# A change to a kernel

A Trainium2 kernel in Tile for eight cores. Each change is traced through the code before it is run; then its result is given, and at the end why.

## The inputs

From the reference program:

~~~python
D_MODEL = 1024
BATCH = 1
SEQ = 256
DEPTH = 2
CHUNK = 64
D_MIX = D_MODEL
N_SUB = 3
EPS = 1e-6
D_FF = ((8 * D_MODEL // 3 + 127) // 128) * 128
M_HEADS = 4
M_DQK = D_MODEL // 16
M_DV = D_MODEL // 8
M_WIDTH = M_HEADS * M_DV
GATE_CAP = 15.0
CONV_WIDTH = D_MODEL // 4
CONV_K = 3
A_HEADS = 4
A_KV_HEADS = 2
A_GROUP = A_HEADS // A_KV_HEADS
A_DH = D_MODEL // 16
A_WIDTH = A_HEADS * A_DH
WINDOW = 128
WIN_CHUNKS = WINDOW // CHUNK
N_BUCKETS = 32
MAX_DISTANCE = 128
SPLIT_SIZES = (M_HEADS * M_DQK, M_HEADS * M_DQK, M_WIDTH, M_HEADS, M_HEADS, M_WIDTH,
               CONV_WIDTH, CONV_WIDTH, CONV_WIDTH,
               A_HEADS * A_DH, A_KV_HEADS * A_DH, A_KV_HEADS * A_DH)
P_IN = sum(SPLIT_SIZES)
kernel_name = 'hybrid_mlstm_conv_swa_block'
_drawn_inputs = setup_float32
def setup_float32(seed: int = 0) -> dict:
    key = jax.random.key(0)
    ks = jax.random.split(key, 18)
    f32 = jnp.float32
    D = D_MODEL
    def nrm(k, shape, scale):
        return jax.random.normal(k, shape, f32) * scale
    return {
        'x': nrm(ks[0], (BATCH, SEQ, D), 1.0),
        'c': nrm(ks[1], (BATCH, D), 1.0),
        'ada_w': nrm(ks[2], (DEPTH, D, N_SUB * 3 * D), 0.5 * D ** -0.5),
        'ada_b': nrm(ks[3], (DEPTH, N_SUB * 3 * D), 0.01),
        'norm_pre': 1.0 + nrm(ks[4], (DEPTH, N_SUB, D), 0.05),
        'norm_post': 1.0 + nrm(ks[5], (DEPTH, N_SUB, D), 0.05),
        'ffn_w_gate': nrm(ks[6], (DEPTH, 2, D, D_FF), D ** -0.5),
        'ffn_w_up': nrm(ks[7], (DEPTH, 2, D, D_FF), D ** -0.5),
        'ffn_w_down': nrm(ks[8], (DEPTH, 2, D_FF, D), D_FF ** -0.5),
        'w_in': nrm(ks[9], (DEPTH, D, P_IN), D ** -0.5),
        'mlstm_igate_bias': nrm(ks[10], (DEPTH, M_HEADS), 0.1),
        'mlstm_fgate_bias': jnp.linspace(3.0, 6.0, M_HEADS, dtype=f32)[None, :]
                            + nrm(ks[11], (DEPTH, M_HEADS), 0.1),
        'mlstm_head_norm': 1.0 + nrm(ks[12], (DEPTH, M_WIDTH), 0.05),
        'conv_w': nrm(ks[13], (DEPTH, CONV_K, CONV_WIDTH), CONV_K ** -0.5),
        'attn_sinks': nrm(ks[14], (DEPTH, A_HEADS), 0.5),
        'rel_bias_table': nrm(ks[15], (N_BUCKETS, A_HEADS), 0.5),
        'w_out': nrm(ks[16], (DEPTH, D_MIX, D), D_MIX ** -0.5),
    }
def setup_float32(seed=0):
    import zlib
    import numpy as np
    out = dict(_drawn_inputs(seed))
    spreads = {}
    factors = {'mlstm_igate_bias': 64.0, 'attn_sinks': 8.0}
    for name, (base, spread) in spreads.items():
        noise = np.random.default_rng([zlib.crc32(name.encode()), seed]).standard_normal(out[name].shape)
        drawn = base * np.exp(spread * noise) if base else spread * noise
        out[name] = jnp.asarray(drawn.astype(out[name].dtype))
    for name, factor in factors.items():
        out[name] = (out[name] * factor).astype(out[name].dtype)
    return out
def setup_inputs():
    return {k: jnp.asarray(v).astype(jnp.bfloat16) for k, v in setup_float32(0).items()}
~~~

## The kernel

This version passes the check below. Parts that the changes do not touch are left out, as marked.

~~~python
import ml_dtypes
import numpy as np
import concourse.bass as bass
from concourse import mybir
BF = mybir.dt.bfloat16
F32 = mybir.dt.float32
I32 = mybir.dt.int32
A = mybir.AluOpType
AF = mybir.ActivationFunctionType
AX = mybir.AxisListType
RG = [list(range(8))]
EPS = 1e-6
NB = 2
T = 128
DFF = 2816
FS = DFF // 8
# ... lines 17 to 31 left out
def _consts():
    ident = np.eye(128, dtype=np.float32)
# ... lines 34 to 37 left out
    kc, qc = j // 64 - 2, i // 64
# ... lines 39 to 42 left out
def kernel(tc, ins, outs):
    nc = tc.nc
    V, S, PE, SP, G = nc.vector, nc.scalar, nc.tensor, nc.sync, nc.gpsimd
# ... lines 46 to 49 left out
    with ExitStack() as es:
        cst = es.enter_context(tc.sbuf_pool(name="cst", bufs=1))
        wk = es.enter_context(tc.sbuf_pool(name="wk", bufs=2))
# ... lines 53 to 56 left out
        def bank(tag, bufs, dt=F32):
            return psp.tile([128, 512 if dt == F32 else 1024], dt, name="ps_" + tag, tag=tag, bufs=bufs)
        def pa():
            return bank("A", 3)
        def pb():
            return bank("B", 2)
# ... lines 63 to 66 left out
        ident, trim, am = kcst[:, 0:128], kcst[:, 128:256], kcst[:, 256:512]
        ohb = cst.tile([32, 384], BF, name="ohb")
        ones = cst.tile([128, 128], BF, name="ones")
        o1024 = cst.tile([128, 128], BF, name="o1024")
        o128 = cst.tile([128, 128], BF, name="o128")
        onesf = cst.tile([128, 128], F32, name="onesf")
        kc = cst.tile([128, 2], F32, name="kc")
# ... lines 74 to 94 left out
        vr2 = cst.tile([72, 128], BF, name="vr2")
# ... lines 96 to 102 left out
        for s in range(4):
            wg.append(cst.tile([128, 8, FS], BF, name=f"wg{s}"))
            wu.append(cst.tile([128, 8, FS], BF, name=f"wu{s}"))
            wd.append(cst.tile([128, 3, 1024], BF, name=f"wd{s}"))
# ... lines 107 to 116 left out
        wo = [cst.tile([128, 1024], BF, name=f"wo{l}") for l in range(2)]
# ... lines 118 to 146 left out
        S.dma_start(out=kcst[:], in_=nc.inline_tensor(k_cst, name="k_cst")[:, :])
# ... lines 148 to 150 left out
        S.dma_start(out=vr1[0:72], in_=ins["ada_b"][0].rearrange("(k p) -> k p", p=128))
        S.dma_start(out=vr0[0:48], in_=ins["norm_pre"].rearrange("l s (k p) -> (l s k) p", p=128))
        S.dma_start(out=vr0[48:96], in_=ins["norm_post"].rearrange("l s (k p) -> (l s k) p", p=128))
        gs_b = cst.tile([128, 3, 8], BF, name="gs_b")
        gb = cst.tile([128, 2, 2], F32, name="gb")
        sk = cst.tile([128, 2, 2], F32, name="sk")
        nsk = cst.tile([128, 2, 2], F32, name="nsk")
# ... lines 158 to 171 left out
        def loads2():
            load_ada(0, 2)
            bias_back()
            load_ffn(1)
        def loads3():
            SP.dma_start(out=vr2[:], in_=ins["ada_b"][1].rearrange("(k p) -> k p", p=128))
            load_ada(1, 0)
            load_ffn(2)
            load_ada(1, 1)
            load_win(1)
            load_ada(1, 2)
            load_ffn(3)
# ... lines 184 to 187 left out
        def sigmoid(o, x, scale=-1.0):
# ... lines 189 to 192 left out
        pt = bank("T", 1, BF)
# ... lines 194 to 200 left out
        vc3 = cst.tile([128, 8], F32, name="vc3")
        vc2 = cst.tile([128, 72], F32, name="vc2")
        def vtrans(vc, vr, n):
            p = bank("T", 1, BF)
            PE.transpose(p[:, 0:n], vr[0:n], ident[0:n, 0:n])
            V.tensor_copy(vc[:, 0:n], p[:, 0:n])
# ... lines 207 to 209 left out
        def exchange(*xs_):
            outs_ = [x[0] for x in xs_]
            with tc.collective(replica_groups=RG, shared_outs=outs_, sems=len(xs_)) as cc:
                incs = []
                for (dst, src, kind), r in zip(xs_, cc.sems):
                    pat = {"repeat": "R p f -> S p R f"} if kind == "ag" else {"rearrange": "R p S f -> S p R f"}
                    incs.append(cc.remote_dma_broadcast_einops(dst, src, remote_sem=r, **pat))
                for (dst, src, kind), r, inc in zip(xs_, cc.sems, incs):
                    cc.wait_inc(r, inc, acquire=[dst])
        msg = {}
        def mods_mm(s):
            l, i = divmod(s, 3)
            pm = bank("T", 1)
            for q in range(3):
                for k in range(8):
                    PE.matmul(pm[:, q:q + 1], lhsT=adw[l][:, i, k, q * 128:q * 128 + 128], rhs=cT[:, k:k + 1], start=k == 0, stop=k == 7)
            ms = wk.tile([128, 3], F32, name="ms")
            V.tensor_copy(ms[:], pm[:, 0:3])
            mg = wk.tile([128, 8, 3], F32, name="mg")
            msg[s] = mg
            return (mg[:], ms[:], "ag")
        def mods_post(s):
            l, i = divmod(s, 3)
            vb = (vc1, vc2)[l]
            mm = wk.tile([128, 8, 3], F32, name="mm")
            V.tensor_tensor(mm[:], msg[s][:], vb[:, 24 * i:24 * i + 24].rearrange("p (r f) -> p r f", f=3), op=A.add)
            m = mm[:].rearrange("p r f -> p (r f)")
            V.scalar_tensor_tensor(av[:, s], m[:, 8:16], 1.0, vc0[:, 8 * s:8 * s + 8], op0=A.add, op1=A.mult)
            V.tensor_copy(bv[:, s], m[:, 0:8])
            V.scalar_tensor_tensor(cv[:, s], m[:, 16:24], 1.0, vc0[:, 48 + 8 * s:56 + 8 * s], op0=A.add, op1=A.mult)
# ... lines 240 to 259 left out
        def t816(nm, dt=F32):
            return wk.tile([128, 8, 16], dt, name=nm)
        def new_h(b):
            hsh[b] = wk.tile([128, 8, 16], BF, name=f"hsh{b}")
        def apply_h(b, s, xa, r):
            u = t816("hu")
            V.tensor_tensor(u[:], xa[:], tk(r[:]), op=A.mult)
            V.tensor_tensor(hsh[b][:], u[:], bk(bv[:, s]), op=A.add)
        ysrc = [None] * NB
        class Steps:
            def __init__(self, d):
                self.d = d
            def __call__(self, *names):
                for n in names:
                    if n in self.d:
                        self.d[n]()
        ALL = "total sq1 cy st1 ln1 ex1 tt x sq2 xa st2 ln2 ex2 u h".split()
        def P2(b, s, yr):
            st = {}
            def total():
                py = bank("Y", 2)
                for r in range(8):
                    PE.matmul(py[:, 0:128], lhsT=ident, rhs=yr[:, r], start=r == 0, stop=r == 7)
                st["py"] = py[:, 0:128].rearrange("p (k t) -> p k t", k=8)
                st["ps"] = bank("Y", 2)
            def stat():
                st["p"] = stats(st["sq"], st["ps"])
            def ln(nm):
                st["r"] = wk.tile([128, 16], F32, name="rs" + nm)
                S.activation(st["r"][:], st["p"][:, 0:16], AF.Ln, bias=kc[:, 0:1])
            def ex():
                S.activation(st["r"][:], st["r"][:], AF.Exp, scale=-0.5)
            def xa():
                st["xa"] = t816("xa")
                V.tensor_tensor(st["xa"][:], xT[b][:], bk(av[:, s + 1]), op=A.mult)
            def sqa():
                st["sq"] = sqr(st["py"], "a")
            def cy():
                st["cy"] = t816("cy")
                V.tensor_tensor(st["cy"][:], st["py"], bk(cv[:, s]), op=A.mult)
            def sqb():
                st["sq"] = sqr(xT[b][:], "b")
            def hu():
                st["u"] = t816("hu")
                V.tensor_tensor(st["u"][:], st["xa"][:], tk(st["r"][:]), op=A.mult)
            def hb():
                V.tensor_tensor(hsh[b][:], st["u"][:], bk(bv[:, s + 1]), op=A.add)
            def tt():
                st["tt"] = t816("tt")
                V.tensor_tensor(st["tt"][:], st["cy"][:], tk(st["r"][:]), op=A.mult)
            def xadd():
                V.tensor_tensor(xT[b][:], xT[b][:], st["tt"][:], op=A.add)
            d = dict(total=total, sq1=sqa, cy=cy, st1=stat, ln1=lambda: ln("a"), ex1=ex, tt=tt, x=xadd)
            if s < 5:
                d.update(sq2=sqb, xa=xa, st2=stat, ln2=lambda: ln("b"), ex2=ex, u=hu, h=hb)
            return Steps(d)
        def warm(n):
            p = bank("T", 1)
            for _ in range(n):
                PE.matmul(p[:, 0:512], lhsT=ident, rhs=kcst[:], start=True, stop=True)
        def down(b, wt, rhs):
            ys = wk.tile([128, 8, 8, 16], BF, name=f"ys{b}", bufs=1)
            ps = [pb(), pb()]
            for hb in range(2):
                for jj in range(4):
                    fb = hb * 4 + jj
                    PE.matmul(ps[hb][:, jj * 128:jj * 128 + 128], lhsT=wt(fb), rhs=rhs, start=True, stop=True)
                evac(ys, ps, hb)
            ysrc[b] = ys[:].rearrange("p s j i -> p s (j i)")
        def hblk(hT, k):
            return hT[:, :, k * 16:k * 16 + 16]
        def ffn1(b, s, f, hT, z):
            act = wk.tile([128, 3, 128], BF, name="act")
            g01, gu2, u01 = pa(), pa(), pa()
            def mm(o_, w, j):
                o, n = FBLK[j]
                for k in range(8):
                    PE.matmul(o_[0:n], lhsT=w[:, k, o:o + n], rhs=hblk(hT, k), start=k == 0, stop=k == 7)
            gc = wk.tile([128, 384], F32, name="gc")
            sg = wk.tile([128, 384], F32, name="sg")
            c01, c2 = (slice(0, 128), slice(0, 256)), (slice(0, 96), slice(256, 384))
            actf = act[:].rearrange("p j t -> p (j t)")
            def sig(c, i):
                if i == 0:
                    S.activation(sg[c], gc[c], AF.Exp, scale=-1.0)
                elif i == 1:
                    S.activation(sg[c], sg[c], AF.Ln, bias=1.0)
                else:
                    S.activation(sg[c], sg[c], AF.Exp, scale=-1.0)
            mm(g01[:, 0:128], wg[f], 0)
            mm(g01[:, 128:256], wg[f], 1)
            V.tensor_scalar(gc[c01], g01[c01], -80.0, None, op0=A.max)
            z("total", "sq1", "cy")
            mm(gu2[:, 0:128], wg[f], 2)
            sig(c01, 0)
            V.tensor_scalar(gc[c2], gu2[0:96, 0:128], -80.0, None, op0=A.max)
            sig(c01, 1)
            z("st1", "ln1")
            mm(u01[:, 0:128], wu[f], 0)
            sig(c01, 2)
            z("ex1")
            sig(c2, 0)
            V.tensor_tensor(gc[c01], gc[c01], sg[c01], op=A.mult)
            mm(u01[:, 128:256], wu[f], 1)
            sig(c2, 1)
            z("tt")
            sig(c2, 2)
            mm(gu2[:, 128:256], wu[f], 2)
            V.tensor_tensor(actf[c01], gc[c01], u01[c01], op=A.mult)
            z("x", "sq2")
            V.tensor_tensor(gc[c2], gc[c2], sg[c2], op=A.mult)
            z("xa")
            V.tensor_tensor(actf[c2], gc[c2], gu2[0:96, 128:256], op=A.mult)
            ys = wk.tile([128, 8, 8, 16], BF, name=f"ys{b}", bufs=1)
            ps = [pb(), pb()]
            def dn(hb, k):
                n = FBLK[k][1]
                for jj in range(4):
                    fb = hb * 4 + jj
                    PE.matmul(ps[hb][:, jj * 128:jj * 128 + 128], lhsT=wd[f][0:n, k, fb * 128:fb * 128 + 128], rhs=act[0:n, k], start=k == 0 and jj == 0, stop=k == 2, skip_group_check=True)
            dn(0, 0)
            dn(0, 1)
            z("st2", "ln2", "ex2", "u", "h")
            dn(1, 0)
            dn(0, 2)
            evac(ys, ps, 0)
            dn(1, 1)
            dn(1, 2)
            evac(ys, ps, 1)
            ysrc[b] = ys[:].rearrange("p s j i -> p s (j i)")
        def evac(ys, ps, hb):
            for eng, j0, j1 in (((S, 0, 4),), ((V, 0, 2), (S, 2, 4)))[hb]:
                dst = ys[:, :, hb * 4 + j0:hb * 4 + j1, :].rearrange("p s j i -> p j s i")
                src = ps[hb][:, j0 * 128:j1 * 128].rearrange("p (j s i) -> p j s i", j=j1 - j0, s=8)
                (S.copy if eng is S else V.tensor_copy)(dst, src)
        wrep = [cst.tile([128, 2, 8, 128], BF, name=f"wrep{l}") for l in range(2)]
        kT = [cst.tile([64, 256], BF, name=f"kT{l}") for l in range(2)]
        vv = [cst.tile([128, 2, 128], BF, name=f"vv{l}") for l in range(2)]
        Gc = [cst.tile([128, 256], F32, name=f"Gc{l}") for l in range(2)]
        Mx = [cst.tile([128, 256], F32, name=f"Mx{l}") for l in range(2)]
        acol = [cst.tile([128, 2], F32, name=f"acol{l}") for l in range(2)]
        uc = [cst.tile([128, 258], F32, name=f"uc{l}") for l in range(2)]
        akT = [cst.tile([128, 256], BF, name=f"akT{l}") for l in range(2)]
        vz = [cst.tile([128, 2, 192], BF, name=f"vz{l}") for l in range(2)]
        bias = cst.tile([128, 2, 256], F32, name="bias")
        for l in range(2):
            G.memset(uc[l][:, 0:2], 0.0)
            G.memset(vz[l][:], 0.0)
        bbs = []
        def bias_out():
            tb2 = cst.tile([32, 2], BF, name="tb2")
            V.tensor_copy(tb2[:], tb_[:, bass.ds(g2 * 2, 2)])
            for h in range(2):
                p = bank("T", 1)
                PE.matmul(p[:, 0:384], lhsT=tb2[:, h:h + 1].to_broadcast([32, 128]), rhs=ohb[:], start=True, stop=True)
                rb = wk.tile([128, 384], BF, name="rb")
                V.tensor_copy(rb[:], p[:, 0:384])
                SP.dma_start(out=drp[h], in_=rb[:])
        def bias_back():
            for h in range(2):
                bb = wk.tile([128, 256], BF, name="bb")
                SP.dma_start(out=bb[:], in_=bass.AP(drp, h * 128 * 384 + 127, [[383, 128], [1, 256]]))
                bbs.append(bb)
        def mixer_setup():
            for l in range(2):
                V.tensor_copy(gb[:, l, 0:1], gs_b[:, 0, bass.ds(h4 + 4 * l, 1)])
                V.tensor_copy(gb[:, l, 1:2], gs_b[:, 1, bass.ds(h4 + 4 * l, 1)])
                V.tensor_copy(sk[:, l], gs_b[:, 2, bass.ds(g2 * 2 + 4 * l, 2)])
            V.tensor_scalar(nsk[:], sk[:], -1.0, None, op0=A.mult)
            vtrans(vc3, vr3, 8)
        def make_wrep(l):
            for q in range(2):
                G.tensor_copy(wrep[l][:, q], w8[l][:, :, bass.ds(h4 + 4 * q, 1)].to_broadcast([128, 8, 128]))
# ... lines 433 to 611 stand in the diff
        for k in range(8):
            PE.transpose(px[:, k * 32:k * 32 + 32], xs[:, k * 128:k * 128 + 128], ident[0:32, 0:32])
        for b in range(NB):
            V.tensor_copy(xT[b][:], px[:, 0:256].rearrange("p (k b t) -> p k b t", k=8, b=2)[:, :, b])
        vtrans(vc1, vr1, 72)
        vtrans(vc0, vr0, 96)
        for q in (48, 64, 72, 88):
            V.tensor_scalar(vc0[:, q:q + 8], vc0[:, q:q + 8], 0.5, None, op0=A.mult)
        sqs = [sqr(xT[b][:], "b") for b in range(NB)]
        sts = [stats(q) for q in sqs]
        rss = [rsq(p, "b") for p in sts]
        loads1()
        mods_post(0)
        hT = [None, None]
        def new_hT(b):
            hT[b] = wk.tile([128, 8, 128], BF, name=f"hT{b}", tag=f"rx{b}")
            return (hT[b][:], hsh[b][:].rearrange("p k t -> p (k t)"), "ag")
        for b in range(NB):
            new_h(b)
            xa = t816("xa")
            V.tensor_tensor(xa[:], xT[b][:], bk(av[:, 0]), op=A.mult)
# ... lines 633 to 677 stand in the diff
            pt = bank("A", 3, BF)
            for k in range(8):
                PE.transpose(pt[0:16, k * 128:k * 128 + 128], xb[:, k], ident)
            xt = wk.tile([16, 1024], BF, name="xt", bufs=1)
            V.tensor_copy(xt[:, 0:512], pt[0:16, 0:512])
            S.copy(xt[:, 512:1024], pt[0:16, 512:1024])
            og = adw[b][0:16].rearrange("p a k f -> p (a k f)")[:, 0:8192].rearrange("p (r f) -> p r f", r=8)
            return og, (og, xt[:], "ag")
        def out_dst(b, og):
            SP.dma_start(out=out[0, b * 128:b * 128 + 128].rearrange("(r i) f -> i r f", i=16), in_=og)
        yr = wk.tile([128, 8, 128], BF, name="yr1", tag="rx1")
        xg0, ex0 = out_src(0)
        exchange((yr[:], ysrc[1], "a2a"), ex0)
        P2(1, 5, yr)(*ALL)
        out_dst(0, xg0)
        xg1, ex1 = out_src(1)
        exchange(ex1)
        out_dst(1, xg1)
~~~

## The check

Each version is built for the chip and then run in the instruction-level simulator with its race detector on. The run must end, and the outputs must be finite and agree with the reference within bounds. A version can fail by a data race, a semaphore race, a deadlock, NaN or inf, wrong values, a read of memory that it has not written, or a refusal by the build. The simulator fills memory that was never written with NaN and refuses most reads of bytes that still belong to an earlier tile. Tile gives a tile its slot at its first write; tiles of one tag take their slots in the order in which the code first writes them, while other ready work may be reordered; a deadlock over slots is found when the kernel is built.

## Change 1, to the kernel above

~~~diff
--- before.py
+++ after.py
@@ -433,179 +433,243 @@
         def proj(o_, w, hT):
             for k in range(8):
                 PE.matmul(o_, lhsT=w[:, k], rhs=hblk(hT, k), start=k == 0, stop=k == 7)
-        def mlstm(b, l, hT, mx, z):
+        class Lazy:
+            def __init__(self, make):
+                self.make, self.t = make, None
+            def __getitem__(self, k):
+                if self.t is None:
+                    self.t = self.make()
+                return self.t[k]
+        def sb(n, shape=(128, 128), dt=F32, **k):
+            return Lazy(lambda: wk.tile(list(shape), dt, name=n, **k))
+        def held(t):
+            G.memset(t[:, 0:1] if len(t.shape) == 2 else t[:, 0, 0:1], 0.0)
+            return t
+        def mlstm(b, l, hT, mx):
             tb = slice(b * 128, b * 128 + 128)
             w = win[l]
-            f128 = lambda n: wk.tile([128, 128], F32, name=n)
-            tf, ti, ab, jk, mt, fl, gs, da, ng = map(f128, ("tf", "ti", "ab", "jk", "mt", "fl", "gs", "da", "ng"))
-            pf, po, pv = pa(), pa(), pa()
-            proj(pf[:, 0:128], wrep[l][:, 1], hT)
-            V.tensor_scalar(tf[:], pf[:, 0:128], gb[:, l, 1:2], -600.0, op0=A.add, op1=A.max)
-            S.activation(tf[:], tf[:], AF.Exp, scale=-2.0 / 15)
-            proj(po[:, 0:128], wrep[l][:, 0], hT)
-            V.tensor_scalar(ti[:], po[:, 0:128], gb[:, l, 0:1], -600.0, op0=A.add, op1=A.max)
-            S.activation(tf[:], tf[:], AF.Ln, bias=1.0)
-            z("total")
-            S.activation(ti[:], ti[:], AF.Exp, scale=-2.0 / 15)
-            S.activation(tf[:], tf[:], AF.Exp, scale=-1.0)
-            z("sq1", "cy")
-            proj(pv[:, 0:128], w[:, :, 0:128], hT)
-            S.activation(tf[:], tf[:], AF.Exp, scale=-30.0, bias=kc[:, 1:2])
-            S.activation(ti[:], ti[:], AF.Ln, bias=1.0)
-            S.activation(tf[:], tf[:], AF.Ln, bias=1.0)
-            z("st1", "ln1")
-            S.activation(ti[:], ti[:], AF.Exp, scale=-1.0)
-            z("ex1")
-            proj(po[:, 128:256], w[:, :, 256:384], hT)
-            proj(po[:, 256:384], w[:, :, 128:256], hT)
-            qT = wk.tile([64, 128], BF, name="qT")
-            V.tensor_copy(qT[:], pv[0:64, 0:128])
-            V.tensor_copy(kT[l][:, tb], pv[64:128, 0:128])
-            gi = 0.0 if b == 0 else Gc[l][:, 127:128]
-            V.tensor_tensor_scan(Gc[l][:, tb], onesf[:], tf[:], gi, op0=A.mult, op1=A.add)
-            pc = pb()
-            for j in range(b + 1):
-                PE.matmul(pc[:, j * 128:j * 128 + 128], lhsT=kT[l][:, j * 128:j * 128 + 128], rhs=qT[:], start=True, stop=True)
-            V.scalar_tensor_tensor(ab[:], ti[:], 30.0, Gc[l][:, tb], op0=A.mult, op1=A.add)
-            z("tt")
-            vf = wk.tile([128, 128], BF, name="vf")
-            S.copy(vf[:], po[:, 128:256])
-            vt = bank("T", 1, BF)
-            PE.transpose(vt[:, 0:128], vf[:], ident)
-            mi = -1e30 if b == 0 else Mx[l][:, 127:128]
-            V.tensor_tensor_scan(Mx[l][:, tb], onesf[:], ab[:], mi, op0=A.mult, op1=A.max)
-            z("x", "sq2")
-            S.copy(vv[l][:, b], vt[:, 0:128])
-            V.tensor_tensor(mt[:], Mx[l][:, tb], trim, op=A.add)
-            V.scalar_tensor_tensor(jk[:], ab[:], 1.0, ident, op0=A.mult, op1=A.mult, accum_out=acol[l][:, b:b + 1])
-            D = wk.tile([128, 2, 128], F32, name="D")
-            if b == 1:
-                S.activation(D[:, 0], Mx[l][:, tb], AF.Exp, scale=-1.0, bias=acol[l][:, 0:1])
-            S.activation(D[:, b], mt[:], AF.Exp, scale=-1.0, bias=acol[l][:, b:b + 1])
-            V.tensor_tensor(fl[:], Gc[l][:, tb], Mx[l][:, tb], op=A.subtract)
-            z("st2", "ln2")
-            warm(2)
-            S.activation(fl[:], fl[:], AF.Exp, bias=kc[:, 1:2])
-            P = wk.tile([128, 2, 128], BF, name="P")
-            for j in range(b + 1):
-                V.scalar_tensor_tensor(P[:, j], pc[:, j * 128:j * 128 + 128], 0.125, D[:, j], op0=A.mult, op1=A.mult)
-            z("xa")
-            pq = pb()
-            pd, pn, pm = pc[:, 256:384], pq[:, 0:128], pq[:, 128:256]
-            for j in range(b + 1):
-                PE.matmul(pd, lhsT=ones[:], rhs=P[:, j], start=j == 0, stop=j == b)
-            for j in range(b + 1):
-                PE.matmul(pn, lhsT=vv[l][:, j], rhs=P[:, j], start=j == 0, stop=j == b)
-            z("ex2")
-            S.activation(da[:], pd, AF.Abs)
-            V.tensor_scalar(gs[:], po[:, 256:384], -80.0, None, op0=A.max)
-            z("u")
-            sn = wk.tile([128, 128], BF, name="sn")
-            S.activation(sn[:], pn, AF.Square)
-            V.tensor_tensor(da[:], da[:], fl[:], op=A.max)
-            PE.matmul(pm, lhsT=o128[:], rhs=sn[:], start=True, stop=True)
-            S.activation(gs[:], gs[:], AF.Exp, scale=-1.0)
-            V.scalar_tensor_tensor(da[:], da[:], EPS, da[:], op0=A.mult, op1=A.mult)
-            z("h")
-            V.tensor_tensor(da[:], da[:], pm, op=A.add)
-            S.activation(gs[:], gs[:], AF.Ln, bias=1.0)
-            S.activation(da[:], da[:], AF.Ln)
-            S.activation(gs[:], gs[:], AF.Exp, scale=-1.0)
-            S.activation(da[:], da[:], AF.Exp, scale=-0.5)
-            V.scalar_tensor_tensor(ng[:], pn, vc3[:, l:l + 1], gs[:], op0=A.mult, op1=A.mult)
-            V.tensor_tensor(mx[:], da[:], ng[:], op=A.mult)
-            warm(3)
-        def conv(b, l, hT, mx, z):
+            tf, ti, ab, jk, mt, fl, gs, da, ng = map(sb, ("tf", "ti", "ab", "jk", "mt", "fl", "gs", "da", "ng"))
+            D = sb("D", (128, 2, 128))
+            P = sb("P", (128, 2, 128), BF)
+            qT = sb("qT", (64, 128), BF)
+            vf = sb("vf", dt=BF)
+            sn = sb("sn", dt=BF)
+            if b == 0:
+                fl, gs = (held(wk.tile([128, 128], F32, name=n)) for n in ("fl", "gs"))
+                P = held(wk.tile([128, 2, 128], BF, name="P"))
+            else:
+                tf, ti = (held(wk.tile([128, 128], F32, name=n)) for n in ("tf", "ti"))
+            pf, pi_, po, pv, pk = (Lazy(pa) for _ in range(5))
+            if b == 0:
+                pi_, pk = po, pf
+            st = {}
+            def act(o, i, f, **k):
+                return lambda: S.activation(o[:], i[:], f, **k)
+            def qTc():
+                V.tensor_copy(qT[:], pv[0:64, 0:128])
+            def kTc():
+                V.tensor_copy(kT[l][:, tb], pv[64:128, 0:128])
+            def scG():
+                gi = 0.0 if b == 0 else Gc[l][:, 127:128]
+                V.tensor_tensor_scan(Gc[l][:, tb], onesf[:], tf[:], gi, op0=A.mult, op1=A.add)
+            def scM():
+                mi = -1e30 if b == 0 else Mx[l][:, 127:128]
+                V.tensor_tensor_scan(Mx[l][:, tb], onesf[:], ab[:], mi, op0=A.mult, op1=A.max)
+            def fpc():
+                for j in range(b + 1):
+                    PE.matmul(pk[:, 256 + j * 128:256 + j * 128 + 128], lhsT=kT[l][:, j * 128:j * 128 + 128], rhs=qT[:], start=True, stop=True)
+            def vtT():
+                st["vt"] = bank("T", 1, BF)
+                PE.transpose(st["vt"][:, 0:128], vf[:], ident)
+            def fD():
+                if b == 1:
+                    S.activation(D[:, 0], Mx[l][:, tb], AF.Exp, scale=-1.0, bias=acol[l][:, 0:1])
+                S.activation(D[:, b], mt[:], AF.Exp, scale=-1.0, bias=acol[l][:, b:b + 1])
+            def fP():
+                for j in range(b + 1):
+                    V.scalar_tensor_tensor(P[:, j], pk[:, 256 + j * 128:256 + j * 128 + 128], 0.125, D[:, j], op0=A.mult, op1=A.mult)
+            def pdn():
+                st["pq"] = bank("B", 2)
+                for c, lt in ((128, lambda j: ones[:]), (0, lambda j: vv[l][:, j])):
+                    for j in range(b + 1):
+                        PE.matmul(st["pq"][:, c:c + 128], lhsT=lt(j), rhs=P[:, j], start=j == 0, stop=j == b)
+            def pq(c):
+                return st["pq"][:, c:c + 128]
+            return Steps(dict(
+                pf=lambda: proj(pf[:, 0:128], wrep[l][:, 1], hT),
+                tfc=lambda: V.tensor_scalar(tf[:], pf[:, 0:128], gb[:, l, 1:2], -600.0, op0=A.add, op1=A.max),
+                pi=lambda: proj(pi_[:, 0:128], wrep[l][:, 0], hT),
+                tic=lambda: V.tensor_scalar(ti[:], pi_[:, 0:128], gb[:, l, 0:1], -600.0, op0=A.add, op1=A.max),
+                Ef=act(tf, tf, AF.Exp, scale=-2.0 / 15),
+                Lf=act(tf, tf, AF.Ln, bias=1.0),
+                Xf=act(tf, tf, AF.Exp, scale=-1.0),
+                E2f=act(tf, tf, AF.Exp, scale=-30.0, bias=kc[:, 1:2]),
+                L2f=act(tf, tf, AF.Ln, bias=1.0),
+                Ei=act(ti, ti, AF.Exp, scale=-2.0 / 15),
+                Li=act(ti, ti, AF.Ln, bias=1.0),
+                Xi=act(ti, ti, AF.Exp, scale=-1.0),
+                qk=lambda: proj(pv[:, 0:128], w[:, :, 0:128], hT),
+                v=lambda: proj(po[:, 128:256], w[:, :, 256:384], hT),
+                o=lambda: proj(po[:, 256:384], w[:, :, 128:256], hT),
+                qTc=qTc, kTc=kTc, G=scG, M=scM,
+                ab=lambda: V.scalar_tensor_tensor(ab[:], ti[:], 30.0, Gc[l][:, tb], op0=A.mult, op1=A.add),
+                pc=fpc,
+                vfc=lambda: S.copy(vf[:], po[:, 128:256]),
+                vtT=vtT,
+                vvc=lambda: S.copy(vv[l][:, b], st["vt"][:, 0:128]),
+                mt=lambda: V.tensor_tensor(mt[:], Mx[l][:, tb], trim, op=A.add),
+                jk=lambda: V.scalar_tensor_tensor(jk[:], ab[:], 1.0, ident, op0=A.mult, op1=A.mult, accum_out=acol[l][:, b:b + 1]),
+                D=fD,
+                fl=lambda: V.tensor_tensor(fl[:], Gc[l][:, tb], Mx[l][:, tb], op=A.subtract),
+                flE=act(fl, fl, AF.Exp, bias=kc[:, 1:2]),
+                P=fP, pdn=pdn,
+                abs=lambda: S.activation(da[:], pq(128), AF.Abs),
+                sn=lambda: S.activation(sn[:], pq(0), AF.Square),
+                pm=lambda: PE.matmul(pq(256), lhsT=o128[:], rhs=sn[:], start=True, stop=True),
+                gs0=lambda: V.tensor_scalar(gs[:], po[:, 256:384], -80.0, None, op0=A.max),
+                gs1=act(gs, gs, AF.Exp, scale=-1.0),
+                gs2=act(gs, gs, AF.Ln, bias=1.0),
+                gs3=act(gs, gs, AF.Exp, scale=-1.0),
+                dmax=lambda: V.tensor_tensor(da[:], da[:], fl[:], op=A.max),
+                dsq=lambda: V.scalar_tensor_tensor(da[:], da[:], EPS, da[:], op0=A.mult, op1=A.mult),
+                add=lambda: V.tensor_tensor(da[:], da[:], pq(256), op=A.add),
+                Ln=act(da, da, AF.Ln),
+                Exp=act(da, da, AF.Exp, scale=-0.5),
+                ng=lambda: V.scalar_tensor_tensor(ng[:], pq(0), vc3[:, l:l + 1], gs[:], op0=A.mult, op1=A.mult),
+                mx=lambda: V.tensor_tensor(mx[:], da[:], ng[:], op=A.mult),
+            ))
+        def conv(b, l, hT, mx):
             o = 2 + b * 128
             w = win[l]
-            pb3, pcx = pa(), pa()
-            proj(pb3[:, 0:128], w[:, :, 0:128], hT)
-            z("total", "sq1", "cy")
-            proj(pcx[:, 0:128], w[:, :, 128:256], hT)
-            z("st1", "ln1")
-            proj(pcx[:, 128:256], w[:, :, 256:384], hT)
-            z("ex1", "tt", "x", "sq2", "xa", "st2", "ln2", "ex2")
-            x_ = wk.tile([128, 128], F32, name="xsc")
-            S.copy(x_[:], pcx[:, 128:256])
+            pb3, pcx = Lazy(pa), Lazy(pa)
             u = uc[l]
-            V.tensor_tensor(u[:, o:o + 128], pcx[:, 0:128], x_[:], op=A.mult)
-            z("u", "h")
             cw = 2 + 3 * l
-            y = wk.tile([128, 128], F32, name="yc")
-            V.tensor_scalar(y[:], u[:, o:o + 128], vc3[:, cw + 2:cw + 3], None, op0=A.mult)
-            V.scalar_tensor_tensor(y[:], u[:, o - 1:o + 127], vc3[:, cw + 1:cw + 2], y[:], op0=A.mult, op1=A.add)
-            V.scalar_tensor_tensor(y[:], u[:, o - 2:o + 126], vc3[:, cw:cw + 1], y[:], op0=A.mult, op1=A.add)
-            V.tensor_tensor(mx[:], pb3[:, 0:128], y[:], op=A.mult)
-            warm(6)
-        def attn(b, l, hT, mx, z):
+            x_ = sb("xsc")
+            y = sb("yc")
+            def c2():
+                proj(pcx[:, 0:128], w[:, :, 128:256], hT)
+                proj(pcx[:, 128:256], w[:, :, 256:384], hT)
+            def fy():
+                V.tensor_scalar(y[:], u[:, o:o + 128], vc3[:, cw + 2:cw + 3], None, op0=A.mult)
+                V.scalar_tensor_tensor(y[:], u[:, o - 1:o + 127], vc3[:, cw + 1:cw + 2], y[:], op0=A.mult, op1=A.add)
+                V.scalar_tensor_tensor(y[:], u[:, o - 2:o + 126], vc3[:, cw:cw + 1], y[:], op0=A.mult, op1=A.add)
+                V.tensor_tensor(mx[:], pb3[:, 0:128], y[:], op=A.mult)
+            return Steps(dict(
+                c1=lambda: proj(pb3[:, 0:128], w[:, :, 0:128], hT),
+                c2=c2,
+                x=lambda: S.copy(x_[:], pcx[:, 128:256]),
+                u=lambda: V.tensor_tensor(u[:, o:o + 128], pcx[:, 0:128], x_[:], op=A.mult),
+                y=fy,
+            ))
+        def attn(b, l, hT, mx):
             tb = slice(b * 128, b * 128 + 128)
             w = win[l]
             nk = 128 * (b + 1)
             j0 = 256 - nk
-            p1, p2, p3 = pa(), pa(), pa()
-            qz = wk.tile([128, 2, 128], BF, name="qz")
-            V.memset(qz[:], 0.0)
-            proj(p1[:, 0:128], w[:, :, 128:256], hT)
-            S.copy(akT[l][0:64, tb], p1[0:64, 0:128])
-            S.copy(akT[l][64:128, tb], p1[0:64, 0:128])
-            z("total")
-            proj(p2[:, 0:128], w[:, :, 0:128], hT)
-            z("sq1", "cy")
-            V.tensor_copy(qz[0:64, 0], p2[0:64, 0:128])
-            V.tensor_copy(qz[64:128, 1], p2[64:128, 0:128])
-            z("st1", "ln1")
-            proj(p3[:, 0:128], w[:, :, 256:384], hT)
-            po, pcs = pb(), pb()
-            for h in range(2):
-                PE.matmul(pcs[:, h * 256:h * 256 + nk], lhsT=qz[:, h], rhs=akT[l][:, 0:nk], start=True, stop=True)
-            z("ex1", "tt", "x", "sq2")
-            vf = wk.tile([128, 128], BF, name="vf")
-            S.copy(vf[:], p3[:, 0:128])
-            pp = wk.tile([128, 2, 256], BF, name="pp")
-            ss = wk.tile([128, 2, 256], F32, name="ss", bufs=1)
-            m = wk.tile([128, 2, 2], F32, name="m")
-            rr = wk.tile([128, 2, 4], F32, name="rr")
-            if b == 0 and l == 0:
+            pcs, p2, p3 = Lazy(pa), Lazy(pa), Lazy(pa)
+            qz = sb("qz", (128, 2, 128), BF)
+            vf = sb("vfa", dt=BF)
+            pp = sb("pp", (128, 2, 256), BF, bufs=1)
+            if b == 0:
+                pp = held(wk.tile([128, 2, 256], BF, name="pp", bufs=1))
+            pT = sb("pT", (128, 2, 256), BF, bufs=1)
+            ss = sb("ss", (128, 2, 256), bufs=1)
+            m = sb("m", (128, 2, 2))
+            rr = sb("rr", (128, 2, 4))
+            st = {}
+            def kc_():
+                S.copy(akT[l][0:64, tb], p2[0:64, 0:128])
+                S.copy(akT[l][64:128, tb], p2[0:64, 0:128])
+            def qzc():
+                V.memset(qz[:], 0.0)
+                V.tensor_copy(qz[0:64, 0], p3[0:64, 0:128])
+                V.tensor_copy(qz[64:128, 1], p3[64:128, 0:128])
+            def fpc():
                 for h in range(2):
-                    V.tensor_tensor(bias[:, h], bbs[h][:], am, op=A.add)
-            V.scalar_tensor_tensor(ss[:, :, 0:nk], pcs[:].rearrange("p (h k) -> p h k", h=2)[:, :, 0:nk], 0.125, bias[:, :, j0:256], op0=A.mult, op1=A.add)
-            z("xa")
-            V.tensor_reduce(m[:, :, 0:1], ss[:, :, 0:nk], axis=AX.X, op=A.max)
-            V.scalar_tensor_tensor(m[:, :, 1], m[:, :, 0], -1.0, nsk[:, l], op0=A.mult, op1=A.min)
-            z("st2", "ln2", "ex2")
-            vt = bank("T", 1, BF)
-            PE.transpose(vt[:, 0:128], vf[:], ident)
-            V.tensor_copy(vz[l][:, b, 64:128], vt[:, 0:64])
-            warm(4)
-            for h in range(2):
-                S.activation(ss[:, h, 0:nk], ss[:, h, 0:nk], AF.Exp, bias=m[:, h, 1:2], accum_out=rr[:, h, 0:1])
-                S.activation(rr[:, h, 1:2], sk[:, l, h:h + 1], AF.Exp, bias=m[:, h, 1:2])
-            z("u", "h")
-            V.tensor_tensor(rr[:, :, 2], rr[:, :, 0], rr[:, :, 1], op=A.add)
-            V.reciprocal(rr[:, :, 3], rr[:, :, 2])
-            for h in range(2):
-                V.tensor_scalar(pp[:, h, 0:nk], ss[:, h, 0:nk], rr[:, h, 3:4], None, op0=A.mult)
-            pt = bank("T", 1, BF)
-            for h in range(2):
-                for j in range(b + 1):
-                    PE.transpose(pt[:, h * 256 + j * 128:h * 256 + j * 128 + 128], pp[:, h, j * 128:j * 128 + 128], ident)
-            pT = wk.tile([128, 2, 256], BF, name="pT")
-            V.tensor_copy(pT[:, :, 0:nk], pt[:, 0:512].rearrange("p (h k) -> p h k", h=2)[:, :, 0:nk])
-            for h in range(2):
-                for j in range(b + 1):
-                    c0 = 64 if h == 0 else 0
-                    PE.matmul(po[:, 0:128], lhsT=vz[l][:, j, c0:c0 + 128], rhs=pT[:, h, j * 128:j * 128 + 128], start=h == 0 and j == 0, stop=h == 1 and j == b)
-            V.tensor_copy(mx[:], po[:, 0:128])
-        def mix1(b, s, l, hT, z):
-            mx = wk.tile([128, 128], BF, name=f"mx{b}")
+                    PE.matmul(pcs[:, h * 256:h * 256 + nk], lhsT=qz[:, h], rhs=akT[l][:, 0:nk], start=True, stop=True)
+            def fss():
+                if b == 0 and l == 0:
+                    for h in range(2):
+                        V.tensor_tensor(bias[:, h], bbs[h][:], am, op=A.add)
+                V.scalar_tensor_tensor(ss[:, :, 0:nk], pcs[:].rearrange("p (h k) -> p h k", h=2)[:, :, 0:nk], 0.125, bias[:, :, j0:256], op0=A.mult, op1=A.add)
+            def vt():
+                st["vt"] = bank("T", 1, BF)
+                PE.transpose(st["vt"][:, 0:128], vf[:], ident)
+            def fmax():
+                V.tensor_reduce(m[:, :, 0:1], ss[:, :, 0:nk], axis=AX.X, op=A.max)
+                V.scalar_tensor_tensor(m[:, :, 1], m[:, :, 0], -1.0, nsk[:, l], op0=A.mult, op1=A.min)
+            def fex():
+                for h in range(2):
+                    S.activation(ss[:, h, 0:nk], ss[:, h, 0:nk], AF.Exp, bias=m[:, h, 1:2], accum_out=rr[:, h, 0:1])
+                    S.activation(rr[:, h, 1:2], sk[:, l, h:h + 1], AF.Exp, bias=m[:, h, 1:2])
+            def frr():
+                V.tensor_tensor(rr[:, :, 2], rr[:, :, 0], rr[:, :, 1], op=A.add)
+                V.reciprocal(rr[:, :, 3], rr[:, :, 2])
+            def fpp():
+                for h in range(2):
+                    V.tensor_scalar(pp[:, h, 0:nk], ss[:, h, 0:nk], rr[:, h, 3:4], None, op0=A.mult)
+            def fpt():
+                st["pt"] = bank("T", 1, BF)
+                for h in range(2):
+                    for j in range(b + 1):
+                        PE.transpose(st["pt"][:, h * 256 + j * 128:h * 256 + j * 128 + 128], pp[:, h, j * 128:j * 128 + 128], ident)
+            def fpo():
+                st["po"] = bank("B", 2)
+                for h in range(2):
+                    for j in range(b + 1):
+                        c0 = 64 if h == 0 else 0
+                        PE.matmul(st["po"][:, 0:128], lhsT=vz[l][:, j, c0:c0 + 128], rhs=pT[:, h, j * 128:j * 128 + 128], start=h == 0 and j == 0, stop=h == 1 and j == b)
+            return Steps(dict(
+                k=lambda: proj(p2[:, 0:128], w[:, :, 128:256], hT),
+                kc=kc_,
+                q=lambda: proj(p3[:, 0:128], w[:, :, 0:128], hT),
+                qzc=qzc,
+                v=lambda: proj(p2[:, 128:256], w[:, :, 256:384], hT),
+                vf=lambda: S.copy(vf[:], p2[:, 128:256]),
+                pc=fpc, ss=fss, vt=vt,
+                vzc=lambda: V.tensor_copy(vz[l][:, b, 64:128], st["vt"][:, 0:64]),
+                max=fmax, ex=fex, rr=frr, pp=fpp, pt=fpt,
+                pT=lambda: V.tensor_copy(pT[:, :, 0:nk], st["pt"][:, 0:512].rearrange("p (h k) -> p h k", h=2)[:, :, 0:nk]),
+                po=fpo,
+                mx=lambda: V.tensor_copy(mx[:], st["po"][:, 0:128]),
+            ))
+        ORDER = dict(
+            m=dict(
+                A="a.pf a.tfc a.Ef a.pi a.tic a.Lf z.total z.sq1 z.cy a.Ei a.Xf a.qk z.st1 a.E2f a.Li z.ln1 a.L2f z.ex1 a.Xi a.v a.o a.qTc a.kTc a.G z.tt a.ab z.x a.pc a.vfc a.vtT z.sq2 a.M z.xa a.vvc z.st2 W2 z.ln2 a.mt a.jk z.ex2 a.D z.u a.fl z.h a.gs0 a.P a.flE a.gs1 a.gs2 a.gs3",
+                B="a.pdn a.abs a.sn a.dmax a.ng a.pm a.dsq a.add a.Ln a.Exp a.mx b.pf b.tfc b.Ef b.pi b.tic b.Lf b.Ei b.Xf",
+                C="b.qk b.E2f b.Li b.L2f b.Xi b.v b.o b.qTc b.kTc b.G b.ab b.pc b.vfc b.vtT z.total b.M z.sq1 z.cy b.vvc b.mt b.jk z.st1 b.D z.ln1 b.fl b.gs0 z.ex1 b.P z.tt b.pdn z.x b.flE b.abs b.sn z.sq2 b.dmax b.pm z.st2 W2 p.post z.xa b.dsq z.ln2 b.add b.gs1 z.ex2 b.gs2 b.Ln z.u b.gs3 b.Exp z.h b.ng b.mx",
+            ),
+            c=dict(
+                A="a.c1 z.total z.sq1 z.cy a.c2 z.st1 z.ln1 z.ex1 z.tt z.x z.sq2 z.xa z.st2 z.ln2 a.x z.ex2 z.u z.h a.u a.y W4",
+                B="",
+                C="b.c1 b.c2 b.x b.u b.y W4 z.total z.sq1 z.cy z.st1 z.ln1 z.ex1 z.tt z.x z.sq2 p.post z.xa z.st2 z.ln2 z.ex2 z.u z.h",
+            ),
+            t=dict(
+                A="a.k a.kc z.total a.q z.sq1 z.cy a.qzc z.st1 z.ln1 a.v z.ex1 a.pc a.vf z.tt z.x z.sq2 a.vt z.xa a.ss z.st2 W2 z.ln2 a.max z.ex2 z.u z.h a.ex a.vzc a.rr a.pp",
+                B="a.pt a.pT a.po a.mx",
+                C="b.k b.kc b.q b.qzc b.v b.pc b.vf b.ss b.vt b.max b.ex b.vzc W2 z.total z.sq1 z.cy b.rr b.pp z.st1 z.ln1 z.ex1 b.pt z.tt z.x z.sq2 b.pT p.post z.xa b.po z.st2 b.mx z.ln2 z.ex2 z.u z.h",
+            ),
+        )
+        def run(order, env):
+            for w in order.split():
+                if w[0] == "W":
+                    warm(int(w[1:]))
+                else:
+                    p, n = w.split(".")
+                    if p != "z":
+                        assert n in env[p].d, w
+                    env[p](n)
+        def arms(part, envs):
             with tc.If(pid < 4) as c1:
-                mlstm(b, l, hT, mx, z)
+                run(ORDER["m"][part], envs["m"])
             with c1.Else():
                 with tc.If(pid < 6) as c2:
-                    conv(b, l, hT, mx, z)
+                    run(ORDER["c"][part], envs["c"])
                 with c2.Else():
-                    attn(b, l, hT, mx, z)
-            down(b, lambda fb: wo[l][:, fb * 128:fb * 128 + 128], mx[:])
+                    run(ORDER["t"][part], envs["t"])
+        def roles(b, l, hT):
+            mx = held(wk.tile([128, 128], BF, name=f"mx{b}"))
+            return mx, {r: f(b, l, hT, mx) for r, f in (("m", mlstm), ("c", conv), ("t", attn))}
         m0 = mods_mm(0)
         exchange(m0)
         px = bank("T", 1, BF)
@@ -633,45 +697,70 @@
             apply_h(b, 0, xa, rss[b])
         exchange(new_hT(0), new_hT(1))
         warm(5)
-        extra = None
-        for n in range(12):
-            s, b = divmod(n, 2)
+        def a2a(b):
+            yr = wk.tile([128, 8, 128], BF, name=f"yr{b}", tag=f"rx{b}")
+            return yr, (yr[:], ysrc[b], "a2a")
+        def ffn_step(b, s, ex, z):
             l, i = divmod(s, 3)
-            p = n - 1
-            ex = []
-            if n >= 2:
-                ex.append(new_hT(b))
-            if n >= 1:
-                ps_, pb_ = divmod(p, 2)
-                yr = wk.tile([128, 8, 128], BF, name=f"yr{pb_}", tag=f"rx{pb_}")
-                ex.append((yr[:], ysrc[pb_], "a2a"))
-                if extra is not None:
-                    ex.append(extra)
-                exchange(*ex)
-                if n == 1 or n == 5:
-                    make_wrep(n // 4)
-                if extra is not None:
-                    mods_post(ps_ + 1)
-                if ps_ < 5:
-                    new_h(pb_)
-            extra = None
-            def mkz():
-                return P2(pb_, ps_, yr) if n >= 1 else Steps({})
-            if i == 1:
-                mix1(b, s, l, hT[b], mkz())
+            ffn1(b, s, 2 * l + i // 2, hT[b], z)
+        def next_mods(s):
+            if s == 5:
+                return []
+            if s == 2:
+                vtrans(vc2, vr2, 72)
+            return [mods_mm(s + 1)]
+        def tail_of(b, s, yr):
+            if s < 5:
+                new_h(b)
+            return P2(b, s, yr)
+        none = Steps({})
+        yr1 = None
+        for s in range(6):
+            l, i = divmod(s, 3)
+            z = none
+            if s > 0:
+                h0 = new_hT(0)
+                if i == 1:
+                    mx0, ra = roles(0, l, hT[0])
+                yr, e = a2a(1)
+                exchange(h0, e)
+                z = tail_of(1, s - 1, yr)
+            if i != 1:
+                ffn_step(0, s, None, z)
+                mm = next_mods(s)
+                warm(2)
+                if s == 0:
+                    bias_out()
+                    loads2()
+                    mixer_setup()
+                yr, e = a2a(0)
+                exchange(*([new_hT(1)] if s > 0 else []), e, *mm)
+                if s == 0:
+                    make_wrep(0)
+                if s == 2:
+                    make_wrep(1)
+                if mm:
+                    mods_post(s + 1)
+                z = tail_of(0, s, yr)
+                ffn_step(1, s, None, z)
+                warm(2)
+                if s == 0:
+                    loads3()
             else:
-                ffn1(b, s, 2 * l + i // 2, hT[b], mkz())
-            if b == 0 and s < 5:
-                if s == 2:
-                    vtrans(vc2, vr2, 72)
-                extra = mods_mm(s + 1)
-            warm(2)
-            if n == 0:
-                bias_out()
-                loads2()
-                mixer_setup()
-            if n == 1:
-                loads3()
+                arms("A", {r: dict(a=ra[r], z=z) for r in ra})
+                h1 = new_hT(1)
+                mx1, rb = roles(1, l, hT[1])
+                exchange(h1)
+                arms("B", {r: dict(a=ra[r], b=rb[r]) for r in ra})
+                down(0, lambda fb: wo[l][:, fb * 128:fb * 128 + 128], mx0[:])
+                mm = next_mods(s)
+                yr, e = a2a(0)
+                exchange(e, *mm)
+                z = tail_of(0, s, yr)
+                post = Steps(dict(post=lambda: mods_post(s + 1)))
+                arms("C", {r: dict(b=rb[r], z=z, p=post) for r in ra})
+                down(1, lambda fb: wo[l][:, fb * 128:fb * 128 + 128], mx1[:])
+                warm(1)
         def out_src(b):
             xb = t816("xb", BF)
             V.tensor_copy(xb[:], xT[b][:])
~~~

### Trace

1. Hunks in order.
 - Hunk 1a: `Lazy`, `sb` and `held` are added. `Lazy` calls `wk.tile` or `pa()` on first indexing; `held` does a one-column `G.memset`.
 - Hunk 1b: `mlstm`, `conv` and `attn` return `Steps`. PSUM tags A, B and T are now taken lazily; `pp` and `pT` get bufs=1, and a tag `vfa` appears.
 - Hunk 1c: `ORDER`, `run`, `arms` and `roles` replace `mix1`, giving three If blocks A, B and C per layer.
 - Hunk 2: the 12-trip loop becomes six trips. Tags `rx0`/`rx1`, `hsh`, `ys` and the exchanges are re-sequenced, and `mods_post` moves into arm C for s=1 and s=4.

2. Does a tile made inside one arm get used in another If block? For m, b=0, part A ends with `a.gs0 a.P a.flE a.gs1 a.gs2 a.gs3`, and B reads P (`pdn`), fl (`dmax`) and gs (`ng`). All three are built by `held` outside the If. For b=1, B writes tf and ti, and C reads them (`b.E2f`, `b.Li`); these are the two held for b=1. For t, `a.pp` is in A and `a.pt` in B, and pp is held when b==0. da, ng, sn, `pq` and `pT` for b=0 live wholly in B. Gc, Mx, acol, kT, vv, vz and akT are persistent. No `wk` tile that `mlstm`, `conv` or `attn` makes crosses blocks without being held.

3. `held` writes one column only; are the rest written before reads? fl, gs, tf and ti are fully written by `fl`, `gs0`, `tfc` and `tic`. For b=0, `P[:, 0]` is written and `pdn` reads only j=0. pp is written on 0:nk=128, and `a.pt` reads j=0 only. mx is written whole by each role: m in B, c in A (`a.y`), t in B. `down(0, ...)` comes after B.

4. Order of steps in m part A: `a.pf a.tfc a.Ef a.pi a.tic a.Lf ... a.Ei a.Xf a.qk ... a.E2f a.Li ... a.L2f ... a.Xi ... a.G ... a.ab ... a.M ... a.mt a.jk ... a.D`. tf goes Exp, Ln, Exp, Exp, Ln, then the scan. ti goes Exp, Ln, Exp, then `ab`. acol is written by `jk` before D. The chain equals the removed one. In C, `b.P` follows `b.D`, `b.pdn` follows `b.vvc`, and `b.ng` follows `b.gs3`. Each word in `ORDER` for a, b and p has a dict entry, so the assert holds.

5. PSUM tag A has 3 slots. m A: pf, po (also `pi_`), pv; `pk` is pf, columns 256:384, written after `tfc` read columns 0:128. m B: pf and pi_ of b=1, two slots. m C: pv, po, pk, three, with pk columns 256:512 for two blocks, exactly 2 KiB in all. c uses two; t uses p2, p3, pcs, three. Tag B needs one bank in B or C, then two in `down`. No count exceeds the slots.

6. Accumulation bits: the Trainium skill's PSUM page says `first_mm` clears the bits of the whole bank on the written quadrants. `pdn` finishes the group at column 128 before it starts that at column 0, and `pm` starts later at 256. No open group is cut. In po, pi_, v and o are separate closed groups.

7. Tag T has one slot. t part A reads `a.vt z.xa a.ss z.st2 W2 ... a.ex a.vzc`: the warm tile is first written before `vzc` reads vt. Is this a slot deadlock? The warm matmuls need vt released, which needs `vzc` on VectorE. `vzc` needs only the transpose. Between W2 and `vzc` stand `z.ln2 a.max z.ex2 z.u z.h a.ex`, none of which uses PE output made after W2, and the arm has no PE step after W2. Since other ready work may be scheduled ahead, `vzc` runs and warm then gets the slot; no cycle. In m A, `a.vvc` precedes W2; in t C, `b.vzc` precedes W2; `b.pT` precedes any later T user.

8. Tail steps. For C, z is `tail_of(0, s, yr)`; `xa` reads `av[:, s + 1]` and `h` reads `bv[:, s + 1]`. All three orders put `p.post` before `z.xa`: `W2 p.post z.xa`, `z.sq2 p.post z.xa`, `b.pT p.post z.xa`. `cy` uses `cv[:, s]` from the earlier post. At s=2, `vtrans(vc2, vr2, 72)` precedes `mods_post(3)`. In A, z is `tail_of(1, s - 1)` and its `av[:, s]` came from the previous trip's post.

9. Tag rx0, 2 slots: hT0 slot 0; s=0 yr0 slot 1; s=1 new hT0 slot 0 (ffn reads done), yr0 slot 1 (old yr0 read in the ffn of b=1); s=2 hT0 slot 0. rx1: hT1 slot 0; s=1 yr1 slot 1, then hT1 slot 0 after the s=0 ffn; s=2 yr1 slot 1, hT1 slot 0. The last trip: s=5 yr0, then yr1 after the loop with the same pattern. Never more than two are live.

10. Sources of exchanges: `h0 = new_hT(0)` at s=1 uses the hsh[0] written by z of `ffn_step(1, 0, ...)`; `exchange(h1)` follows arms A, whose `z.h` writes hsh[1]; at s=2 hsh[0] comes from C. `roles(0, ...)` follows `new_hT(0)`, so it captures the new tile. At s=5 `next_mods` returns [], and P2 has no `h`, so no unwritten hsh is sent. ys0 and ys1 have one slot each, and each is exchanged before its next evac.

11. Slots of held tags: fl, gs and P alternate held (b=0), lazy (b=1), 2 slots each. tf and ti: lazy in A, then held by roles(1). pp with one slot: held b=0 is last read in B, lazy b=1 is written in C, and layer 1 is held after that. pT: B then C. No waiting ring.

12. Space: `vfa` adds 2×256 = 512 bytes, while pp and pT each lose 1024, so the pool shrinks by 1536 bytes.

13. Operand legality: `held` runs on GpSimd in SBUF only. `add`, `ng`, `u`, `P` and `y` each take one PSUM tensor, within the one-PSUM-input rule for VectorE. p2 holds k and v in one bank; `kc` on ScalarE precedes the v matmul in code, and Tile serialises same-bank pairs of two engines.

14. Setup timing: `bias_out`, `loads2` and `mixer_setup` run at s=0 before the mixer; `loads3` follows the second ffn; `make_wrep(1)` follows the s=2 second exchange, as at n=5 before. `bias` is made in t A of layer 0 and read later by the same cores. The c arm of B is empty; no printed line shows that being refused.

15. Forecast: no fault was found. The riskiest accesses are the T-slot inversion in t part A, closed by `vzc` depending only on the transpose, and the values carried between If blocks, closed by `held`. The empty arm is the remaining uncertainty. The version is expected to pass.

Verdict before the run: it passes the check (chance of passing: 75 in 100).

### Result

The version passed the check.

## Why change 1 passed

A near version read memory that it had not written, or went out of bounds:

~~~text
concourse.bass_interp.WorkerFailure: Worker process crashed during simulation: 1 (exit code 1), 3 (exit code 1), 5 (exit code 1), 6 (exit code 1), 7 (exit code 1), 8 (exit code 1)
Worker 1 raised RuntimeError: Attempt to read data for sbuf tensor av_196 (id: 50) accessed memory that's uninitialized
(The other workers' errors are in this exception's `raised`, and on stderr.)
~~~

From that version to this one:

~~~diff
--- before.py
+++ after.py
@@ -638,15 +638,15 @@
                 A="a.pf a.tfc a.Ef a.pi a.tic a.Lf z.total z.sq1 z.cy a.Ei a.Xf a.qk z.st1 a.E2f a.Li z.ln1 a.L2f z.ex1 a.Xi a.v a.o a.qTc a.kTc a.G z.tt a.ab z.x a.pc a.vfc a.vtT z.sq2 a.M z.xa a.vvc z.st2 W2 z.ln2 a.mt a.jk z.ex2 a.D z.u a.fl z.h a.gs0 a.P a.flE a.gs1 a.gs2 a.gs3",
                 B="a.pdn a.abs a.sn a.dmax a.ng a.pm a.dsq a.add a.Ln a.Exp a.mx b.pf b.tfc b.Ef b.pi b.tic b.Lf b.Ei b.Xf",
-                C="b.qk b.E2f b.Li b.L2f b.Xi b.v b.o b.qTc b.kTc b.G b.ab b.pc b.vfc b.vtT z.total b.M z.sq1 z.cy b.vvc b.mt b.jk z.st1 b.D z.ln1 b.fl b.gs0 z.ex1 b.P z.tt b.pdn z.x b.flE b.abs b.sn z.sq2 b.dmax b.pm z.st2 W2 z.xa b.dsq z.ln2 b.add b.gs1 z.ex2 b.gs2 b.Ln z.u b.gs3 b.Exp z.h b.ng b.mx",
+                C="b.qk b.E2f b.Li b.L2f b.Xi b.v b.o b.qTc b.kTc b.G b.ab b.pc b.vfc b.vtT z.total b.M z.sq1 z.cy b.vvc b.mt b.jk z.st1 b.D z.ln1 b.fl b.gs0 z.ex1 b.P z.tt b.pdn z.x b.flE b.abs b.sn z.sq2 b.dmax b.pm z.st2 W2 p.post z.xa b.dsq z.ln2 b.add b.gs1 z.ex2 b.gs2 b.Ln z.u b.gs3 b.Exp z.h b.ng b.mx",
             ),
             c=dict(
                 A="a.c1 z.total z.sq1 z.cy a.c2 z.st1 z.ln1 z.ex1 z.tt z.x z.sq2 z.xa z.st2 z.ln2 a.x z.ex2 z.u z.h a.u a.y W4",
                 B="",
-                C="b.c1 b.c2 b.x b.u b.y W4 z.total z.sq1 z.cy z.st1 z.ln1 z.ex1 z.tt z.x z.sq2 z.xa z.st2 z.ln2 z.ex2 z.u z.h",
+                C="b.c1 b.c2 b.x b.u b.y W4 z.total z.sq1 z.cy z.st1 z.ln1 z.ex1 z.tt z.x z.sq2 p.post z.xa z.st2 z.ln2 z.ex2 z.u z.h",
             ),
             t=dict(
                 A="a.k a.kc z.total a.q z.sq1 z.cy a.qzc z.st1 z.ln1 a.v z.ex1 a.pc a.vf z.tt z.x z.sq2 a.vt z.xa a.ss z.st2 W2 z.ln2 a.max z.ex2 z.u z.h a.ex a.vzc a.rr a.pp",
                 B="a.pt a.pT a.po a.mx",
-                C="b.k b.kc b.q b.qzc b.v b.pc b.vf b.ss b.vt b.max b.ex b.vzc W2 z.total z.sq1 z.cy b.rr b.pp z.st1 z.ln1 z.ex1 b.pt z.tt z.x z.sq2 b.pT z.xa b.po z.st2 b.mx z.ln2 z.ex2 z.u z.h",
+                C="b.k b.kc b.q b.qzc b.v b.pc b.vf b.ss b.vt b.max b.ex b.vzc W2 z.total z.sq1 z.cy b.rr b.pp z.st1 z.ln1 z.ex1 b.pt z.tt z.x z.sq2 b.pT p.post z.xa b.po z.st2 b.mx z.ln2 z.ex2 z.u z.h",
             ),
         )
@@ -758,6 +758,6 @@
                 exchange(e, *mm)
                 z = tail_of(0, s, yr)
-                arms("C", {r: dict(b=rb[r], z=z) for r in ra})
-                mods_post(s + 1)
+                post = Steps(dict(post=lambda: mods_post(s + 1)))
+                arms("C", {r: dict(b=rb[r], z=z, p=post) for r in ra})
                 down(1, lambda fb: wo[l][:, fb * 128:fb * 128 + 128], mx1[:])
                 warm(1)
~~~

The easiest break is the tail in part C at s=1. `z = tail_of(0, s, yr)` makes `xa` multiply by `av[:, s + 1]`, which is `av[:, 2]`. `mods_post(0)` and `mods_post(1)` have written only columns 0 and 1, so `mods_post(2)` must come first in code order.

This version ensures that with `post = Steps(dict(post=lambda: mods_post(s + 1)))`, passed as `p=post`, and with `p.post` ahead of `z.xa` in all three roles: `z.st2 W2 p.post z.xa`, `z.sq2 p.post z.xa` and `b.pT p.post z.xa`. `z.h`, which reads `bv[:, s + 1]`, comes later still.

The near version called `mods_post(s + 1)` after `arms("C", ...)`. Tile derives dependencies from the order in which the code makes accesses, so the read stands before the first write and the later write can only wait for it. The simulator reported that tensor: "sbuf tensor av_196 ... uninitialized". The message names no column or instruction; in the printed code the first read of an unwritten `av` column is `xa` in part C at s=1, and the lines that differ move only that write. Six workers crashed, but only worker 1's error is printed. The deciding rule is the check's ban on unwritten reads, shown by the message, together with code order. Nothing was run on a chip.

The trace in hindsight. The forecast was right. Step 8 decided it: it found `p.post` before `z.xa` in all three orders and traced `av[:, s]` in part A to the previous trip's post. Recounted, that holds for s=1 (`av[:, 2]`) and s=4 (`av[:, 5]`). Step 15 ranked the T-slot order and the held tiles as riskiest, whereas the near version broke at the place step 8 had closed. The pass settles the doubt of step 14 over the empty `B=""`, and shows no slot deadlock from the W2 tile before `a.vzc` in step 7. No step used a guess about left-out lines to reach the finding.

To carry over. When a pipelined tail is moved into branch arms, check in every arm that the call writing each per-step column, here `mods_post(s + 1)` for `av` and `bv`, stands in code order before the tail step that first reads that column.
